# A change to a kernel

A Trainium2 kernel in Tile. Each change is traced through the code before it is run; then its result is given, and at the end why.

## The inputs

From the reference program:

~~~python
D_MODEL = 1024
BATCH = 1
SEQ = 512
DEPTH = 2
HEAD_DIM = 64
GROUP_HEADS = 4
GROUP_WIDTH = GROUP_HEADS * HEAD_DIM
N_GROUPS = 4
MIX_WIDTH = N_GROUPS * GROUP_WIDTH
BLOCK = 128
NEG_INF = -1e30
FOX_H = GROUP_HEADS
FOX_BIAS_INIT = 3.0
MLA_H = GROUP_HEADS
MLA_Q_RANK = D_MODEL // 4
MLA_KV_RANK = D_MODEL // 8
MLA_NOPE = HEAD_DIM
MLA_ROPE = HEAD_DIM // 2
MLA_V = HEAD_DIM
ROPE_THETA = 10000.0
SB_H = GROUP_HEADS
SWA_H = GROUP_HEADS
SWA_KV_H = 2
WINDOW = 128
D_FF = ((8 * D_MODEL + 767) // 768) * 256
ALPHA = (2.0 * DEPTH) ** 0.25
BETA = (8.0 * DEPTH) ** -0.25
SPLIT_SIZES = (
    FOX_H * HEAD_DIM, FOX_H * HEAD_DIM, FOX_H * HEAD_DIM, FOX_H,
    MLA_Q_RANK, MLA_KV_RANK, MLA_ROPE,
    SB_H * HEAD_DIM, SB_H * HEAD_DIM, SB_H * HEAD_DIM,
    SWA_H * HEAD_DIM, SWA_KV_H * HEAD_DIM, SWA_KV_H * HEAD_DIM,
)
IN_WIDTH = sum(SPLIT_SIZES)
MIX_WIDTH_2 = D_MODEL
DA_WIDTH = MIX_WIDTH_2 // 2
SC_WIDTH = MIX_WIDTH_2 // 4
DA_HEAD_DIM = 64
Q_BLOCK = 128
def setup_inputs(seed=0):
    out = dict(first_inputs(seed))
    for name, value in second_inputs(seed + 1).items():
        if name != "x":
            out[name + "_2"] = value
    return out
def setup_inputs(seed=0):
    import zlib
    import numpy as np
    out = dict(_drawn_inputs(seed))
    spreads = {}
    factors = {'fox_b_f': 26.392,
     'mla_g_q': 8.0,
     'mla_g_kv': 4.183,
     'swa_sinks': 3.68,
     'mix_g': 2.832,
     'ffn1_norm_2': 4.28,
     'lam_k1_2': 5.857,
     'lam_k2_2': 8.0,
     'subln_gain_2': 20.45,
     'lru_conv_b_2': 13.626,
     'lru_ba_2': 170.939,
     'lru_bx_2': 64.0,
     'ffn2_norm_2': 6.345,
     'final_norm_2': 21.102,
     'mix_norm_2': 3.077,
     'lru_wa_2': 3.109}
    for name, (base, spread) in spreads.items():
        noise = np.random.default_rng([zlib.crc32(name.encode()), seed]).standard_normal(out[name].shape)
        drawn = base * np.exp(spread * noise) if base else spread * noise
        out[name] = __import__('jax').numpy.asarray(drawn.astype(out[name].dtype))
    for name, factor in factors.items():
        out[name] = (out[name] * factor).astype(out[name].dtype)
    return out
~~~

## The kernel

This version passes the check below. Parts that the changes do not touch are left out, as marked.

~~~python
import math
from contextlib import ExitStack
import numpy as np
import concourse.bass as bass
import concourse.tile as tile
from concourse import mybir
from concourse._compat import with_exitstack
F32 = mybir.dt.float32
F32R = mybir.dt.float32r
BF16 = mybir.dt.bfloat16
I32 = mybir.dt.int32
AF = mybir.ActivationFunctionType
ALU = mybir.AluOpType
AX = mybir.AxisListType
P = 128
S = 512
D = 1024
ND = D // P
# ... lines 19 to 23 left out
NEG = -1e30
# ... lines 25 to 30 left out
def _constants():
# ... lines 32 to 36 left out
    anti = np.ascontiguousarray(ident[::-1])
# ... lines 38 to 40 left out
    alibi = np.where(band[:, None, :], -slopes[None, :, None] * dist[:, None, :], NEG).astype(np.float32)
# ... lines 42 to 44 left out
    cos, sin = np.cos(ang).T, np.sin(ang).T
    c32 = np.concatenate([cos, cos], 0)
    s32 = np.concatenate([-sin, sin], 0)
    sc = np.float32(96.0 ** -0.5)
    rope = np.concatenate([c32, s32, c32 * sc, s32 * sc], 0).astype(np.float32)
    sel = np.zeros((P, 4, P), np.float32)
    for h in range(4):
        sel[64 + h, h] = 1.0
        sel[96 + h, h] = 1.0
# ... lines 54 to 65 left out
    return {"c_causal": causal, "c_strict": strict, "c_ident": ident, "c_anti": anti,
            "c_alibi": alibi, "c_rope": rope, "c_sel": sel, "c_gate": gate, "c_oh": oh,
            "c_t5m": np.ascontiguousarray(t5m)}
@with_exitstack
def model_kernel(ctx: ExitStack, tc: tile.TileContext, A: dict, out: bass.AP, n1=DEPTH, n2=DEPTH):
    nc = tc.nc
    V, T, SC, G = nc.vector, nc.tensor, nc.scalar, nc.gpsimd
    gp = ctx.enter_context(tc.tile_pool(name="gp", bufs=1))
    wp = ctx.enter_context(tc.tile_pool(name="wp", bufs=1))
    tp = ctx.enter_context(tc.tile_pool(name="tp", bufs=1))
    sp = ctx.enter_context(tc.tile_pool(name="sp", bufs=3))
# ... lines 77 to 86 stand in the diff
        return pp.tile([P, 512], F32, tag="pv", bufs=1, name=name)
    def tmp(name="tmp"):
        return tp.tile([P, 512], F32, tag="tmp", bufs=6, name=name)
    pend = []
    def tick(us, run=False):
        for p in pend:
            p[0] -= us
        while run and pend and pend[0][0] <= 0:
            pend.pop(0)[1]()
    def later(us, fn, after=False):
        last = max([p[0] for p in pend], default=0.0)
        pend.append([last + us if after else max(us, last), fn])
    def flush():
        while pend:
            pend.pop(0)[1]()
    gp.tile([P, 96], F32, name="lead")
    sp.tile([P, 40], F32, name="foot", bufs=1)
    X = gp.tile([P, ND, S], F32, name="X")
    XH = gp.tile([P, ND, S], F32R, name="XH")
    XL = gp.tile([P, ND, S], F32R, name="XL")
# ... lines 107 to 111 left out
    def wchunk(w, r0, nkt, c0, ncol, split=True, parts=1, place=None):
        raw = wp.tile([P, 1056], F32, tag="raw", bufs=3, name="raw")
# ... lines 114 to 117 left out
        hv, lv = place if place is not None else wsplit(nkt, ncol)
        if place is None:
            SC.copy(hv, rv)
        for i in range(0, nkt, nkt // parts):
            ks = slice(i, i + nkt // parts)
            if place is not None:
                SC.copy(hv[:, ks], rv[:, ks])
            V.tensor_sub(lv[:, ks], rv[:, ks], hv[:, ks].bitcast(F32))
        return hv, lv
    def wsplit(nkt, ncol):
        hi = wp.tile([P, 1024], F32R, tag="whi", bufs=4, name="whi")
# ... lines 129 to 131 left out
    def mm3(ps, wh, wl, xh, xl, start, stop, us):
        T.matmul(ps, wh, xh, start=start, stop=False)
        T.matmul(ps, wh, xl, start=False, stop=False)
        T.matmul(ps, wl, xh, start=False, stop=stop)
        tick(us, True)
# ... lines 137 to 147 left out
    def rsqrt(ve, n, out=None):
# ... lines 149 to 156 left out
        for i in range(3):
            V.tensor_mul(q, y, y)
            V.tensor_mul(q, q, hv)
            V.scalar_tensor_tensor(y if i < 2 or out is None else out, q, 1.5, y, op0=ALU.add, op1=ALU.mult)
        return y if out is None else out
# ... lines 162 to 176 left out
        ps = pvt("wake")
# ... lines 178 to 227 left out
    identb = gp.tile([P, P], BF16, name="identb")
    masks = {nm: gp.tile([P, P], BF16, name=nm) for nm in ("c_causal", "c_strict")}
    def load_masks(ap_):
        raws = [ap_.tile([P, 512], F32, tag="PT", bufs=2, name="mraw")[:, :P] for _ in masks]
        for nm, raw in zip(masks, raws):
            G.dma_start(raw, A[nm])
        V.tensor_copy(identb, ident)
        for nm, raw in zip(masks, raws):
# ... lines 236 to 265 left out
    class Norm1:
# ... lines 267 to 271 left out
        def pair(self, q, ps):
            if q == 0:
                with tc.high_priority(offset=PRIO):
                    for t in range(2):
                        V.scalar_tensor_tensor(X[:, t], X[:, t], ALPHA, ps[t], op0=ALU.mult, op1=ALU.add)
                    V.tensor_add(SA, X[:, 0], X[:, 1])
                def stats():
                    st = pvt("st")
                    tok_sums(st, 0, SA, range(NB), qcol)
                    m0 = sp.tile([P, NB], F32, tag="m0", name="m0")
                    self.m0 = m0
                    def bc():
                        bp = sct()
                        for j in range(NB):
                            bcast(bp[:, j * P:(j + 1) * P], m0[:, j:j + 1])
                            tick(0.11)
                        with tc.high_priority(offset=PRIO):
                            for t in (2, 3, 0, 1, 4, 5, 6, 7):
                                if t < 2:
                                    V.tensor_sub(X[:, t], X[:, t], bp)
                                    self.square(t)
                                else:
                                    V.scalar_tensor_tensor(X[:, t], X[:, t], ALPHA, bp,
                                                           op0=ALU.mult, op1=ALU.subtract)
                                if t == 3 and self.then is not None:
                                    self.then()
                    with tc.high_priority(offset=PRIO):
                        V.tensor_copy(m0, st[:, :NB])
                    later(1.0, bc)
                later(2.0, stats)
                return
            for m in range(2):
                t = 2 * q + m
                V.tensor_add(X[:, t], X[:, t], ps[m])
                G.tensor_add(SA, SA, X[:, t])
                self.square(t)
        def bank(self, hh, t0, bank):
# ... lines 309 to 317 left out
        def half(self, hh, banks):
# ... lines 319 to 324 left out
            def stats():
# ... lines 326 to 328 left out
                with tc.high_priority(offset=PRIO):
                    nm = sp.tile([P, 2], F32, tag="nmean", name="nmean")
# ... lines 331 to 373 left out
            if hh and self.nxt is not None:
                later(0.0, self.rest)
    def out_pairs(w, nkt, hview, consume, qs):
        for q in qs:
            pq = [mmt("o"), mmt("o")]
            for k0 in range(0, nkt, 4):
                n = min(4, nkt - k0)
                wh, wl = wchunk(w, k0 * P, n, q * 256, 256)
                for m in range(2):
                    c = slice(m * P, (m + 1) * P)
# ... lines 384 to 387 left out
    def out_halves(w, nkt, hview, consume, qs, bank=None, ahead=False):
        want = [(q, k0) for q in qs for k0 in range(0, nkt, 4)]
        got = {}
        if ahead:
            got = {(q, k0): wchunk(w, k0 * P, 4, q * 256, 256) for q, k0 in want}
            return lambda: halves(nkt, hview, consume, qs, bank, w, want, got)
        halves(nkt, hview, consume, qs, bank, w, want, got)
    def halves(nkt, hview, consume, qs, bank, w, want, got):
        for hh in range(2):
            hs = slice(hh * HALF, (hh + 1) * HALF)
            banks = {q: mmt("oh") for q in qs}
# ... lines 399 to 401 left out
            seen = {q: 0 for q in qs}
            for q, k0 in order:
# ... lines 404 to 407 left out
                for m in range(2):
                    c = slice(m * P, (m + 1) * P)
                    for k in range(n):
                        hi, lo = hview(k0 + k)
                        first = seen[q] == 0
                        seen[q] += 1
                        mm3(banks[q][:, m * HALF:(m + 1) * HALF], wh[:, k, c], wl[:, k, c], hi[:, hs], lo[:, hs],
                            first, seen[q] == 2 * nkt, MH)
                if bank is not None and seen[q] == 2 * nkt:
                    bank(hh, 2 * q, banks[q])
            flush()
            consume(hh, [(2 * q, banks[q]) for q in qs])
    def half_units(units, between=None):
        res = []
        for hh in range(2):
            if hh:
                flush()
                if between is not None:
                    between()
            hs = slice(hh * HALF, (hh + 1) * HALF)
            banks = [mmt("hg"), mmt("hg")]
            for k in range(ND):
                for u in range(2):
                    wh, wl = units[u][k // 4]
                    for m in range(2):
                        c = slice(m * P, (m + 1) * P)
                        mm3(banks[u][:, m * HALF:(m + 1) * HALF], wh[:, k % 4, c], wl[:, k % 4, c],
                            XH[:, k, hs], XL[:, k, hs], k == 0 and m == 0, k == ND - 1 and m == 1, MH)
            res.append(banks)
        return res
    def half_group(w0, c0, w1, c1):
        ch = []
        for k0 in (0, 4):
            ch.append((wchunk(w0, k0 * P, 4, c0, 256, parts=PARTS), wchunk(w1, k0 * P, 4, c1, 256, parts=PARTS)))
        return half_units(list(zip(*ch)))
    def g_unit(w, c0, evac, ncol=256, bank=mmt, ch=None, parts=1):
        if ch is None:
            ch = [wchunk(w, k0 * P, 4, c0, ncol, parts=parts) for k0 in (0, 4)]
        yield from g_chunks(ch, evac, ncol, bank)
# ... lines 447 to 462 stand in the diff
                T.matmul(ps, XH[:, k, js], wh[:, k % 4], start=(k == 0), stop=False)
# ... lines 464 to 471 stand in the diff
    class Fill:
        def __init__(self, gens):
            self.gens, self.done, self.last, self.credit = list(gens), 0, 1000, 0.0
        def pull(self, last=1000):
            while self.gens and self.done < last:
                try:
                    return next(self.gens[0])
                except StopIteration:
                    self.gens.pop(0)
                    self.done += 1
            return None
        def fill(self, us):
            self.credit += us
            while self.credit > 0:
                c = self.pull(self.last)
                if c is None:
                    self.credit = 0
                    return
                self.credit -= c
# ... lines 491 to 496 stand in the diff
            HL = [fp.tile([P, 2, S], F32R, name=f"hl{p}") for p in range(NPAIR)]
            def evac(g, u, hi, lo, bcv, shape):
                def v(ap):
                    return ap.rearrange("p (m s) -> p m s", m=2) if shape == 2 else ap
                if bcv is not None:
                    gs, us = tmp("gs"), tmp("us")
                    V.tensor_mul(v(gs), v(g), bcv)
                    V.tensor_mul(v(us), v(u), bcv)
                    SC.activation(gs, gs, AF.Silu)
                    V.tensor_mul(us, gs, us)
                    h = us
                else:
                    gs, h = tmp("gs"), tmp("h")
                    SC.activation(gs, g, AF.Silu)
                    V.tensor_mul(h, gs, u)
                SC.copy(hi, v(h))
                V.tensor_sub(lo, v(h), hi.bitcast(F32))
            gnext = []
            for p in range(NPAIR):
                if p == 4 and mid is not None:
                    mid()
                if p == 0 and first_half:
                    if res is None:
                        res = half_group(gate, 0, up, 0)
                    if box is not None:
                        rms_later(box, 1.0)
                        drain(g_unit(gate, 256, lambda m, ps: gnext.append(ps), bank=sct))
                        flush()
                    for hh in range(2):
                        hs = slice(hh * HALF, (hh + 1) * HALF)
                        bcv = None
                        if box is not None:
                            bcv = BC[:, hs].unsqueeze(1).to_broadcast([P, 2, HALF])
                        evac(res[hh][0], res[hh][1], HH[p][:, :, hs], HL[p][:, :, hs], bcv, 2)
                    continue
                gps, gnext = gnext, []
                if not gps:
                    drain(g_unit(gate, p * 256, lambda m, ps: gps.append(ps), ch=ch[0] if p == 1 else None))
                if p == 0:
                    flush()
                def up_evac(m, ps):
                    evac(gps[m], ps, HH[p][:, m], HL[p][:, m], BC if box is not None else None, 1)
# ... lines 539 to 541 left out
            tail(down, 2 * NPAIR, hview)
# ... lines 543 to 549 left out
    class Step:
        def tr(self, ap_):
            n = len(self.kb)
            pt = ptt()
            for a in range(n):
                T.transpose(pt[:, a * P:(a + 1) * P], self.pr[:, a * P:(a + 1) * P], ident)
                tick(0.11)
            self.pts = ap_.tile([P, 512], F32, tag="PT", bufs=2, name="PT")
            pt_evac(self.pts[:, :n * P], pt[:, :n * P])
        def pvs(self):
            for a, j in enumerate(self.kb):
                T.matmul(self.pv_out(), self.pts[:, a * P:(a + 1) * P], self.vfn(j),
                         start=(a == 0), stop=(a == len(self.kb) - 1))
                tick(0.215)
            if self.fin is not None:
                self.fin()
    def run_steps(steps, ap_, fill, quota, lag=2):
        n = len(steps)
        live = []
# ... lines 569 to 578 left out
    def layer1(l):
        w_in = A["w_in"][l]
        with tc.tile_pool(name="at1", bufs=1) as ap_:
            O = [ap_.tile([P, NB, 256], F32, tag=f"O{g}", name=f"O{g}") for g in range(4)]
            rope = ap_.tile([P, S], F32, name="rope")
            sel = ap_.tile([P, 4, P], F32R, name="sel")
            bf = ap_.tile([P, 32], F32, name="bf")[:, 0:1]
            alibi = ap_.tile([P, 4, 256], BF16, name="alibi")
# ... lines 587 to 623 left out
            for k0 in range(0, ND, 2):
# ... lines 625 to 634 left out
                ks = slice(k0 % 4, k0 % 4 + 2)
# ... lines 636 to 695 left out
            CR = ap_.tile([P, S], F32R, name="CR")
# ... lines 697 to 713 left out
            fox = {}
            def fq_evac(m, ps):
                if m == 0:
                    fox["qk"] = ap_.tile([P, 4, S], F32, tag="qk", name="foxqk")
                SC.activation(fox["qk"][:, m], ps, AF.Copy, scale=0.125)
            def fk_evac(m, ps):
                V.tensor_copy(fox["qk"][:, 2 + m], ps)
# ... lines 721 to 726 left out
            late = {}
            def sq_evac(m, ps):
                if m == 0:
                    late["sqk"] = ap_.tile([P, 4, S], F32, tag="m1", name="sqk")
                SC.activation(late["sqk"][:, m], ps, AF.Copy, scale=0.125)
            def sk_evac(m, ps):
                V.tensor_copy(late["sqk"][:, 2 + m], ps)
            def sv_evac(j, ps):
                if j == 0:
                    late["sv"] = ap_.tile([P, NB, 256], F32, tag="m2", name="sv")
                SC.copy(late["sv"][:, j], ps)
            mla = {}
            def g_mla_w():
# ... lines 740 to 756 left out
                for j in range(NB):
                    js = slice(j * P, (j + 1) * P)
                    ps = mmt("mv")[:, :256].rearrange("p (h d) -> p h d", h=4)
                    T.matmul(ps, LH[:, 2, js], kvh[:, :, 64:128], start=True, stop=False)
                    T.matmul(ps, LH[:, 2, js], kvl[:, :, 64:128], start=False, stop=False)
                    T.matmul(ps, LL[:, 2, js], kvh[:, :, 64:128], start=False, stop=True)
                    tick(MH, True)
# ... lines 764 to 784 left out
            wd = {}
            def wq_evac(m, ps):
                if m == 0:
                    wd["qk"] = ap_.tile([P, 4, S], F32, tag="qk", name="wqk")
                SC.activation(wd["qk"][:, m], ps, AF.Copy, scale=0.125)
            def wkv_evac(m, ps):
                if m == 0:
                    for kv in range(2):
                        SC.copy(wd["qk"][0:64, 2 + kv], ps[64 * kv:64 * kv + 64])
                        V.tensor_copy(wd["qk"][64:128, 2 + kv], ps[64 * kv:64 * kv + 64])
                else:
                    vt = tmp("vt")
                    SC.copy(vt, ps)
                    def fn():
                        vp = ptt()
                        for j in range(NB):
                            T.transpose(vp[:, j * P:(j + 1) * P], vt[:, j * P:(j + 1) * P], ident)
                            tick(0.11)
                        wd["v"] = ap_.tile([P, 544], F32, tag="wv", name="wv")
                        V.tensor_copy(wd["v"][:, :S], vp)
                    later(1.0, fn)
            def norm_group(g):
                ss = sp.tile([P, NB], F32, tag="ss", name="ss")
                for i in range(NB):
                    jk = tmp("jk")
                    SC.activation(jk[:, :256], O[g][:, i], AF.Square, accum_out=ss[:, i:i + 1])
# ... lines 811 to 813 left out
                for i in range(NB):
                    V.tensor_scalar(O[g][:, i], O[g][:, i], r[:, i:i + 1], None, op0=ALU.mult)
            def turn_group(g, c):
                ps = (mmt if g else sct)("tg")
                for i in range(NB):
                    T.transpose(ps[:, i * P:(i + 1) * P], O[g][:, i, c * P:(c + 1) * P], ident)
                    tick(0.11)
                split_scaled(XH[:, 2 * g + c], XL[:, 2 * g + c], ps, col("mix_g", 8 * l + 2 * g + c))
            wo = {}
            w_o = A["w_o"][l]
            def xview(k):
                return XH[:, k], XL[:, k]
            def g_wo(q, ks, start, stop):
                for k in ks:
                    if (q, k // 4) not in wo:
                        wo[q, k // 4] = wchunk(w_o, (k // 4) * 512, 4, q * 256, 256)
                    wh, wl = wo[q, k // 4]
# ... lines 831 to 847 stand in the diff
                return pr["pv"][:, b * 256 + i * 64:b * 256 + (i + 1) * 64]
            def pv_all(pr, b):
                return pr["pv"][:, b * 256:(b + 1) * 256].rearrange("p (i d) -> p i d", i=NB)
            def soft_step(h, i, scores, kb, vfn, extra, hd, pr, b, Og, use_sink):
                def make():
                    st = Step()
                    if i == 0:
                        hd["rs"] = sp.tile([P, NB], F32, tag="rs", name="rs")
                        hd["nm"] = sp.tile([P, NB], F32, tag="nm", name="nm")
# ... lines 857 to 863 stand in the diff
                    st.pr = ap_.tile([P, 512], F32, tag="PR", bufs=4, name="PR")
                    SC.activation(st.pr[:, :nk], s[:, :nk], AF.Exp, bias=nm[:, i:i + 1], accum_out=rs[:, i:i + 1])
                    st.kb, st.vfn, st.fin = kb, vfn, None
                    st.pv_out = lambda: pv_place(pr, b, i)
                    if i == NB - 1:
                        def fin():
                            if use_sink:
                                V.tensor_scalar(nm, nm, sink[:, h:h + 1], None, op0=ALU.add)
                                SC.activation(nm, nm, AF.Exp)
                                V.tensor_add(rs, rs, nm)
                            ri = sp.tile([P, NB], F32, tag="ri", name="ri")
                            V.reciprocal(ri, rs)
                            V.tensor_tensor(Og[:, :, h * 64:(h + 1) * 64], pv_all(pr, b),
                                            ri.unsqueeze(2).to_broadcast([P, NB, 64]), ALU.mult)
                        st.fin = fin
                    return st
                return make
            sticks = [0]
            def stick_step(h, i, pr, b):
# ... lines 883 to 892 stand in the diff
                        om, cp = [ap_.tile([P, 3 * S], F32, tag=tg, name=nm_)[:, :544]
                                  for tg, nm_ in (("LH", "om2"), ("LL", "cp2"))]
                    else:
                        om, cp = [ap_.tile([P, 544], F32, tag=tg, bufs=1, name=tg) for tg in ("om", "cp")]
                    SC.activation(be[:, :nk], s[:, :nk], AF.Sigmoid)
                    SC.activation(om[:, :nk], s[:, :nk], AF.Sigmoid, scale=-1.0)
                    V.memset(cp[:, nk:nk + 1], 1.0)
                    V.tensor_tensor_scan(cp[:, 0:nk][:, ::-1], om[:, :nk][:, ::-1], om[:, :nk][:, ::-1], 1.0,
                                         ALU.mult, ALU.bypass)
                    V.tensor_mul(be[:, :nk], be[:, :nk], cp[:, 1:nk + 1])
                    st.pr, st.kb, st.fin = be, list(range(i + 1)), None
                    st.vfn = lambda j: late["sv"][:, j, h * 64:(h + 1) * 64]
                    st.pv_out = lambda: pv_place(pr, b, i)
                    if i == NB - 1:
# ... lines 907 to 914 stand in the diff
                hd, pr = {}, {}
                for i in range(NB):
                    nk = (i + 1) * P
                    def scores(h=h, i=i, nk=nk):
                        s = sct()
                        T.matmul(s[:, :nk], mla[h][0][:, i * P:(i + 1) * P], mla[h][1][:, :nk], start=True, stop=False)
                        tick(nk * 4 / 2400)
                        return s
                    steps.append(((0, 1, 3, 4)[h], soft_step(
                        h, i, scores, list(range(i + 1)), lambda j, h=h: mla["v"][:, j, h * 64:(h + 1) * 64],
                        lambda s, i=i: cmask(s, i, "c_causal"), hd, pr, 0, O[1], False)))
            for u in range(2):
                hds, pr = [{}, {}], {}
                for i in range(NB):
# ... lines 929 to 944 stand in the diff
                    for b in range(2):
                        steps.append((7, stick_step(2 * u + b, i, pr, b)))
            for u in range(2):
                hds, pr = [{}, {}], {}
# ... lines 949 to 969 stand in the diff
            wkv = g_unit(w_in, 2212, wkv_evac, parts=PARTS)
            for _ in range(8):
                next(wkv)
            flush()
            drain(gw)
            drain(g_mla_qk(0))
            for _ in range(4):
                next(wkv)
            fill = Fill([g_mla_qk(1), wkv, g_mla_qk(2), g_mla_qk(3),
# ... lines 979 to 981 left out
            limits = {0: 2, 4: 3, 8: 4, 12: 7, 32: 10, 48: 1000}
            quotas = {0: 1.5, 32: 1.75, 48: 0.9, 52: 0.35, 57: 0.5}
            at = {}
            def on(s, *fns):
                at.setdefault(s, []).extend(fns)
# ... lines 987 to 993 stand in the diff
            on(54, lambda: turn_group(3, 0), more(1, (2, 3), True))
            on(55, lambda: turn_group(3, 1), more(0, (6, 7), False), more(1, (6, 7), False))
            on(57, lambda: turn_group(2, 0))
            on(58, lambda: turn_group(2, 1), more(0, (4, 5), False), more(1, (4, 5), False))
            quo = [0]
            def quota(s):
                fill.last = limits.get(s, fill.last)
# ... lines 1001 to 1005 left out
            def ffn_chunk(i, u):
# ... lines 1007 to 1013 left out
                pre[u].append(wchunk((A["w_gate"], A["w_up"])[u][l], 512 * i, 4, 0, 256, parts=4,
                                     place=[x.rearrange("p (k c) -> p k c", c=256) for x in t]))
            for j, iu in enumerate(((0, 0), (0, 1), (1, 0), (1, 1))):
                on(59 + 2 * j, lambda iu=iu: ffn_chunk(*iu))
            run_steps(steps, ap_, fill, quota, LAG)
            norm_group(0)
            later(TG, lambda: turn_group(0, 0))
            later(0.0, lambda: turn_group(0, 1))
            fill.need(1000)
            flush()
            ln = Norm1(lambda t: col("ln1_g", 8 * l + t), lambda t: col("ln1_b", 8 * l + t))
# ... lines 1025 to 1032 stand in the diff
                for w in (A["w_gate"][l], A["w_up"][l]):
                    ch1.append([wchunk(w, k0 * P, 4, 256, 256) for k0 in (0, 4)])
            with tc.manual_schedule(engines={mybir.EngineType.DVE, mybir.EngineType.Activation}):
                last()
                res = half_units(pre, second_pair)
        nxt = None
# ... lines 1039 to 1041 left out
        def tail2(down, nkt, hview):
            out_pairs(down, nkt, hview, ln2.pair, (0, 1))
            out_halves(down, nkt, hview, ln2.half, (2, 3), ln2.bank)
# ... lines 1045 to 1049 left out
    def setup2():
        LQ = tmp("LQ").rearrange("p (a c) -> p a c", a=4)
        for i, nm in enumerate(("lam_q1_2", "lam_k1_2", "lam_q2_2", "lam_k2_2")):
            G.dma_start(LQ[:, i], A[nm].rearrange("l d -> (l d)").partition_broadcast(P))
# ... lines 1054 to 1089 left out
        def fn():
            ps = pvt()
            T.matmul(ps[:8, :384], rb, oh[:32, :384], start=True, stop=True)
# ... lines 1093 to 1095 left out
    def layer2(l):
        w_in = A["w_in_2"][l]
        box = {}
        def res_pair(nxt, scale):
            def f(q, ps):
                for m in range(2):
                    t = 2 * q + m
                    V.scalar_tensor_tensor(X[:, t], ps[m], scale, X[:, t], op0=ALU.mult, op1=ALU.add)
                    if nxt is not None:
# ... lines 1105 to 1112 left out
        def final_tail(down, nkt, hview):
# ... lines 1114 to 1121 left out
            def consume(hh, banks):
                hs = slice(hh * HALF, (hh + 1) * HALF)
                js = (2 * hh, 2 * hh + 1)
                bank = banks[0][1].rearrange("p (m s) -> p m s", m=2)
# ... lines 1126 to 1157 left out
        with tc.tile_pool(name="at2", bufs=1) as ap_:
            YH = ap_.tile([P, ND, S], F32R, name="YH")
            YL = ap_.tile([P, ND, S], F32R, name="YL")
            anti = ap_.tile([P, P], F32R, name="anti")
# ... lines 1162 to 1168 left out
            drain(g_unit(w_in, 0, lambda m, ps: keep.append(ps)))
# ... lines 1170 to 1209 left out
            for m in range(2):
                for which, bn in enumerate(("lru_ba_2", "lru_bx_2")):
                    ps = mmt("bd")
                    T.matmul(ps, bds[m, which], xr[m], start=True, stop=True)
                    tick(0.86, True)
# ... lines 1215 to 1218 left out
            for m in range(2):
                a = ap_.tile([P, S], F32, tag="PR0", bufs=3, name="a")
                SC.activation(a, g2[m, 0], AF.Exp, scale=nsp[:, 2 * l + m:2 * l + m + 1])
                lru.append(a)
            ps_ = []
            for m in range(2):
# ... lines 1225 to 1235 left out
                ps_.append(p)
            for m in range(2):
                SC.activation(ps_[m], ps_[m], AF.Sqrt)
            for m in range(2):
                p, ig = ps_[m], g2[m, 1]
# ... lines 1241 to 1270 left out
            T5 = {}
            def bias(h):
# ... lines 1273 to 1275 left out
                G.dma_start(traw, src)
                T5[h] = [ap_.tile([P, 2, 256], F32R, tag=tg, bufs=2, name=tg) for tg in ("TH", "TL")]
                SC.copy(T5[h][0], traw)
                G.tensor_sub(T5[h][1], traw, T5[h][0].bitcast(F32))
            bias(0)
            def da_step(h, i, a, hd):
# ... lines 1282 to 1307 stand in the diff
                        SC.activation(pa[:, :nk], s[:, :nk], AF.Exp, bias=nm[:, a, i:i + 1],
                                      accum_out=rs[:, a, i:i + 1])
                    if a == 0:
                        hd["p0"] = pa
                        return None
                    p0 = hd["p0"]
                    c = sp.tile([P, 1], F32, tag="cc", name="cc")
                    with tc.high_priority(offset=AFTER):
                        V.reciprocal(c, rs[:, 1, i:i + 1])
                        V.scalar_tensor_tensor(c, c, lamc[:, l:l + 1], rs[:, 0, i:i + 1], op0=ALU.mult, op1=ALU.mult)
                        V.scalar_tensor_tensor(p0[:, :nk], pa[:, :nk], c, p0[:, :nk], op0=ALU.mult, op1=ALU.subtract)
                    st.pr, st.kb, st.fin = p0, list(range(i + 1)), None
                    st.vfn = lambda j: v[:, j, h * P:(h + 1) * P]
                    def pv_out():
                        if "pv" not in hd:
                            hd["pv"] = pvt()
                        return hd["pv"][:, i * P:(i + 1) * P]
                    st.pv_out = pv_out
                    if i == NB - 1:
                        def fin():
# ... lines 1328 to 1330 left out
                            V.scalar_tensor_tensor(o, hd["pv"].rearrange("p (i d) -> p i d", i=NB), -1.0,
# ... lines 1332 to 1341 left out
                            def fn():
                                ps = ptt()
                                for i_ in range(NB):
                                    T.transpose(ps[:, i_ * P:(i_ + 1) * P], o[:, i_], ident)
                                    tick(0.11)
                                split_scaled(YH[:, h], YL[:, h], ps, col("subln_gain_2", l))
                            later(10.0, fn)
                        st.fin = fin
                    return st
                return make
            fill = Fill([g_unit(w_in, 1792, sc_c_evac), g_unit(w_in, 2048, sc_x_evac),
# ... lines 1353 to 1367 stand in the diff
                            yield MF
            live = []
# ... lines 1370 to 1375 stand in the diff
                if s < len(seq):
                    h, i, a = seq[s]
                    st = da_step(h, i, a, hds[h])()
                    if st is not None:
# ... lines 1380 to 1386 stand in the diff
                    tail.fill(0.75)
                if s >= 7 and s % 2 == 1 and (s - 7) // 2 < 16:
                    live[(s - 7) // 2].pvs()
            while tail.pull() is not None:
                pass
            drain(g_wo([0, 1, 2], False, False))
            flush()
            p2 = [sct("o"), sct("o")]
            def pair2(k0, first):
                wh, wl = wchunk(w_o, k0 * P, 4, 512, 256)
                for kk in range(4):
                    for m in range(2):
                        c = slice(m * P, (m + 1) * P)
                        mm3(p2[m], wh[:, kk, c], wl[:, kk, c], YH[:, k0 + kk], YL[:, k0 + kk],
                            first and kk == 0, not first and kk == 3, MF)
            pair2(4, True)
            drain(g_wo([3], False, True))
# ... lines 1404 to 1409 stand in the diff
            rms_later(box)
        tail = final_tail if l == n2 - 1 else ffn_tail(lambda t: col("ffn1_norm_2", 8 * (l + 1) + t))
        ffn(A["ffn2_gate_2"][l], A["ffn2_up_2"][l], A["ffn2_down_2"][l], box, False, tail)
    if not n1:
        load_columns()
        with tc.tile_pool(name="xin", bufs=1) as xp_:
# ... lines 1416 to 1423 left out
    if n2 and not n1:
        setup2()
        for t in range(ND):
# ... lines 1427 to 1432 left out
    if not n2:
        for j in range(NB):
            for hh in range(2):
                ps = mmt("fin")
                for t in range(4):
                    T.transpose(ps[:, t * P:(t + 1) * P], X[:, 4 * hh + t, j * P:(j + 1) * P], ident)
# ... lines 1439 to 1448 left out
def kernel(**inputs):
# ... lines 1450 to 1457 left out
    for name, a in arrays.items():
        aps[name] = nc.dram_tensor(name, a.shape, mybir.dt.from_np(a.dtype), kind="ExternalInput").ap()
    out = nc.dram_tensor("out", (1, S, D), F32, kind="ExternalOutput").ap()
# ... lines 1461 to 1464 left out
~~~

## The check

Each version is built for the chip and then run in the instruction-level simulator with its race detector on. The run must end, and the outputs must be finite and agree with the reference within bounds. A version can fail by a data race, a semaphore race, a deadlock, NaN or inf, wrong values, a read of memory that it has not written, or a refusal by the build. The simulator fills memory that was never written with NaN and refuses most reads of bytes that still belong to an earlier tile. Tile gives a tile its slot at its first write; tiles of one tag take their slots in the order in which the code first writes them, while other ready work may be reordered; a deadlock over slots is found when the kernel is built.

## Change 1, to the kernel above

~~~diff
--- before.py
+++ after.py
@@ -77,10 +77,33 @@
     pp = ctx.enter_context(tc.tile_pool(name="pp", bufs=1, space=bass.MemoryType.PSUM))
     dp = ctx.enter_context(tc.tile_pool(name="dp", bufs=1, space=bass.MemoryType.DRAM))
     ctx.enter_context(tc.manual_schedule(engines={mybir.EngineType.PE}))
+    banks = {"mm": [0, 1, 2, 3], "sc": [4, 5]}
+    held = {}
+    def in_turn(kind, name):
+        i = next(i for i in banks[kind] if i not in held.values())
+        banks[kind].remove(i)
+        banks[kind].append(i)
+        t = pp.tile([P, 512], F32, tag=f"bank{i}", bufs=1, name=name)
+        last[0] = i
+        return t
+    last = [0]
+    def hold(key):
+        held[key] = last[0]
+    def let_go(*keys):
+        for key in keys:
+            del held[key]
     def mmt(name="mm"):
-        return pp.tile([P, 512], F32, tag="mm", bufs=4, name=name)
+        return in_turn("mm", name)
     def sct(name="sc"):
-        return pp.tile([P, 512], F32, tag="sc", bufs=2, name=name)
+        return in_turn("sc", name)
+    def more_scores():
+        assert not held and len(banks["mm"]) == 4
+        banks["sc"] += banks["mm"][2:]
+        del banks["mm"][2:]
+    def more_sums(first):
+        n = slice(0, 2) if first else slice(2, 4)
+        banks["mm"] = banks["sc"][n] + banks["mm"]
+        del banks["sc"][n]
     def ptt():
         return pp.tile([P, 512], F32, tag="pt", bufs=1, name="pt")
     def pvt(name="pv"):
@@ -447,16 +470,20 @@
     def g_chunks(ch, evac, ncol=256, bank=mmt):
         for m in range(ncol // P):
             ps = bank("u")
+            hold("unit")
             c = slice(m * P, (m + 1) * P)
             for k in range(ND):
                 wh, wl = ch[k // 4]
                 mm3(ps, wh[:, k % 4, c], wl[:, k % 4, c], XH[:, k], XL[:, k], k == 0, k == ND - 1, MF)
+                if k == ND - 1:
+                    let_go("unit")
+                    evac(m, ps)
                 yield MF
-            evac(m, ps)
     def g_unit_tok(w, c0, evac):
         ch = [wchunk(w, k0 * P, 4, c0, 256) for k0 in (0, 4)]
         for j in range(NB):
             ps = mmt("ut")[:, :256]
+            hold("unit")
             js = slice(j * P, (j + 1) * P)
             for k in range(ND):
                 wh, wl = ch[k // 4]
@@ -464,8 +491,10 @@
                 T.matmul(ps, XH[:, k, js], wl[:, k % 4], start=False, stop=False)
                 T.matmul(ps, XL[:, k, js], wh[:, k % 4], start=False, stop=(k == ND - 1))
                 tick(MH, True)
+                if k == ND - 1:
+                    let_go("unit")
+                    evac(j, ps)
                 yield MH
-            evac(j, ps)
     def drain(g):
         for _ in g:
             pass
@@ -491,6 +520,9 @@
         def need(self, n):
             while self.done < n and self.pull() is not None:
                 pass
+        def settle(self):
+            while held:
+                self.credit -= self.pull()
     def ffn(gate, up, down, box, first_half, tail, mid=None, res=None, ch=(None, None)):
         with tc.tile_pool(name="ffn", bufs=1) as fp:
             HH = [fp.tile([P, 2, S], F32R, name=f"hh{p}") for p in range(NPAIR)]
@@ -831,17 +863,28 @@
                     for m in range(2):
                         if start and k == ks[0]:
                             wo["ps", 2 * q + m] = mmt("o")
+                            hold(2 * q + m)
                         c = slice(m * P, (m + 1) * P)
                         mm3(wo["ps", 2 * q + m], wh[:, k % 4, c], wl[:, k % 4, c], XH[:, k], XL[:, k],
                             start and k == ks[0], stop and k == ks[-1], MF)
                         yield MF
-            def pair_scores(nk, pr, b, ops):
-                if b == 0:
-                    pr["s"] = [sct(), sct()]
-                    for b_ in range(2):
-                        T.matmul(pr["s"][b_][:, :nk], *ops(b_), start=True, stop=False)
-                    tick(nk * 8 / 2400)
-                return pr["s"][b]
+            def pair_scores(pr, b, i, groups, widths, ops, extra):
+                if b == 0 and i == groups[0][0]:
+                    for g in groups:
+                        bank, off = [sct(), sct()], 0
+                        for j in g:
+                            for b_ in range(2):
+                                pr["s", j, b_] = bank[b_][:, off:off + widths[j]]
+                                T.matmul(pr["s", j, b_], *ops(b_, j), start=(j == g[0]), stop=False)
+                            tick(widths[j] * 4 / 2400 + 0.2)
+                            off += widths[j]
+                    for g in groups:
+                        for j in g:
+                            for b_ in range(2):
+                                extra(pr["s", j, b_], b_, j, j == g[-1])
+                return pr["s", i, b]
+            def together(i):
+                return [(0, 1)] if i < 2 else [(2,), (3,)]
             def pv_place(pr, b, i):
                 if "pv" not in pr:
                     pr["pv"] = pvt()
@@ -857,7 +900,8 @@
                     rs, nm = hd["rs"], hd["nm"]
                     nk = len(kb) * P
                     s = scores()
-                    extra(s)
+                    if extra is not None:
+                        extra(s)
                     V.tensor_reduce(nm[:, i:i + 1], s[:, :nk], axis=AX.X, op=ALU.max, negate=True)
                     if use_sink:
                         V.tensor_tensor(nm[:, i:i + 1], nm[:, i:i + 1], nsink[:, h:h + 1], ALU.min)
@@ -883,10 +927,10 @@
                 def make():
                     st = Step()
                     nk = (i + 1) * P
-                    s = pair_scores(nk, pr, b, lambda c: (
-                        late["sqk"][64 * c:64 * c + 64, h // 2, i * P:(i + 1) * P],
-                        late["sqk"][64 * c:64 * c + 64, 2 + h // 2, :nk]))
-                    cmask(s, i, "c_strict")
+                    s = pair_scores(pr, b, i, together(i), [P, 2 * P, 3 * P, 4 * P], lambda c, j: (
+                        late["sqk"][64 * c:64 * c + 64, h // 2, j * P:(j + 1) * P],
+                        late["sqk"][64 * c:64 * c + 64, 2 + h // 2, :(j + 1) * P]),
+                        lambda s, c, j, last: cmask(s, j, "c_strict", last))
                     be = ap_.tile([P, 512], F32, tag="PR", bufs=4, name="be")
                     odd, sticks[0] = sticks[0] % 2, sticks[0] + 1
                     if odd:
@@ -907,8 +951,8 @@
                         st.fin = lambda: SC.copy(O[2][:, :, h * 64:(h + 1) * 64], pv_all(pr, b))
                     return st
                 return make
-            def cmask(s, i, nm):
-                T.matmul(s[:, i * P:(i + 1) * P], identb, masks[nm], start=False, stop=True)
+            def cmask(s, i, nm, last=True):
+                T.matmul(s[:, i * P:(i + 1) * P], identb, masks[nm], start=False, stop=last)
                 tick(0.11)
             steps = []
             for h in range(4):
@@ -929,16 +973,16 @@
                     for b in range(2):
                         h = 2 * u + b
                         kb = [i] if i == 0 else [i - 1, i]
-                        def scores(i=i, b=b, u=u, kb=kb, pr=pr):
-                            return pair_scores(len(kb) * P, pr, b, lambda c: (
-                                wd["qk"][64 * c:64 * c + 64, u, i * P:(i + 1) * P],
-                                wd["qk"][64 * c:64 * c + 64, 2 + u, kb[0] * P:(kb[-1] + 1) * P]))
-                        def extra(s, h=h, kb=kb):
-                            T.matmul(s[:, :len(kb) * P], identb, alibi[:, h, 256 - len(kb) * P:], start=False, stop=True)
+                        def extra(s, c, j, last, u=u):
+                            T.matmul(s, identb, alibi[:, 2 * u + c, 256 - min(j + 1, 2) * P:], start=False, stop=last)
                             tick(0.11)
+                        def scores(i=i, b=b, u=u, pr=pr, extra=extra):
+                            return pair_scores(pr, b, i, [(0, 1) if i < 2 else (2, 3)], [P] + [2 * P] * 3, lambda c, j: (
+                                wd["qk"][64 * c:64 * c + 64, u, j * P:(j + 1) * P],
+                                wd["qk"][64 * c:64 * c + 64, 2 + u, max(j - 1, 0) * P:(j + 1) * P]), extra)
                         steps.append((4, soft_step(
                             h, i, scores, kb, lambda j, u=u: wd["v"][:, j * P + u * 64:j * P + (u + 1) * 64],
-                            extra, hds[b], pr, b, O[3], True)))
+                            None, hds[b], pr, b, O[3], True)))
             for u in range(2):
                 pr = {}
                 for i in range(NB):
@@ -949,21 +993,22 @@
                 for i in range(NB):
                     for b in range(2):
                         h, nk = 2 * u + b, (i + 1) * P
-                        def scores(i=i, b=b, u=u, nk=nk, pr=pr):
-                            return pair_scores(nk, pr, b, lambda c: (
-                                fox["qk"][64 * c:64 * c + 64, u, i * P:(i + 1) * P],
-                                fox["qk"][64 * c:64 * c + 64, 2 + u, :nk]))
-                        def extra(s, h=h, i=i, nk=nk):
-                            T.matmul(s[:, :nk], sel[:, h], CR[:, :nk], start=False, stop=False)
+                        def extra(s, c, j, last, u=u):
+                            nk = (j + 1) * P
+                            T.matmul(s, sel[:, 2 * u + c], CR[:, :nk], start=False, stop=False)
                             tick(max(0.11, nk / 2400))
-                            cmask(s, i, "c_causal")
+                            cmask(s, j, "c_causal", last)
+                        def scores(i=i, b=b, u=u, pr=pr, extra=extra):
+                            return pair_scores(pr, b, i, [(i,)], [P, 2 * P, 3 * P, 4 * P], lambda c, j: (
+                                fox["qk"][64 * c:64 * c + 64, u, j * P:(j + 1) * P],
+                                fox["qk"][64 * c:64 * c + 64, 2 + u, :(j + 1) * P]), extra)
                         def values(j, h=h):
                             while len(fv_done) <= j:
                                 fill.pull()
                             return fv[:, j, h * 64:(h + 1) * 64]
                         steps.append((9, soft_step(
                             h, i, scores, list(range(i + 1)), values,
-                            extra, hds[b], pr, b, O[0], False)))
+                            None, hds[b], pr, b, O[0], False)))
             gw = g_mla_w()
             next(gw)
             drain(g_unit(w_in, 1956, wq_evac, parts=PARTS))
@@ -987,7 +1032,9 @@
             def more(q, ks, start):
                 return lambda: fill.gens.append(g_wo(q, ks, start, False))
             LAG = 3
+            on(15, fill.settle, more_scores)
             on(16 + LAG + 1, lambda: norm_group(1))
+            on(47, lambda: more_sums(False))
             on(32 + LAG + 1, lambda: norm_group(3))
             on(48 + LAG + 1, lambda: fill.need(10), flush, lambda: turn_group(1, 0), lambda: norm_group(2))
             on(53, lambda: turn_group(1, 1), more(0, (2, 3), True))
@@ -1025,8 +1072,9 @@
             ln.pace = True
             drain(g_wo(0, (0, 1), False, True))
             ln.pair(0, [wo["ps", 0], wo["ps", 1]])
+            let_go(0, 1)
             drain(g_wo(1, (0, 1), False, True))
-            ln.then = lambda: ln.pair(1, [wo["ps", 2], wo["ps", 3]])
+            ln.then = lambda: (ln.pair(1, [wo["ps", 2], wo["ps", 3]]), let_go(2, 3))
             last = out_halves(w_o, ND, xview, ln.half, (2, 3), ln.bank, ahead=True)
             ch1 = []
             def second_pair():
@@ -1282,26 +1330,35 @@
                 def make():
                     st = Step()
                     nk = (i + 1) * P
-                    nb_ = min(nk, 256)
                     if i == 2 and a == 0 and h < 3:
                         bias(h + 1)
                     if i == 0 and a == 0:
                         hd["rs"] = sp.tile([P, 2, NB], F32, tag="rs2", name="rs2")
                         hd["nm"] = sp.tile([P, 2, NB], F32, tag="nm2", name="nm2")
                     rs, nm = hd["rs"], hd["nm"]
-                    if a == 0:
-                        hd["s"] = [sct(), sct()]
-                        for b in range(2):
-                            ps_ = slice(64 * b, 64 * b + 64)
-                            T.matmul(hd["s"][b][:, :nk], q[ps_, h, i * P:(i + 1) * P], k[ps_, h, :nk],
-                                     start=True, stop=False)
-                        tick(nk * 8 / 2400)
-                        for b in range(2):
-                            for w in range(2):
-                                T.matmul(hd["s"][b][:, nk - nb_:nk], anti, T5[h][w][:, b, 256 - nb_:],
-                                         start=False, stop=(w == 1))
-                        tick(0.44)
-                    s = hd["s"][a]
+                    if a == 0 and i in (0, 2):
+                        groups = [(0, 1)] if i == 0 else [(2,), (3,)]
+                        for g in groups:
+                            bank, off = [sct(), sct()], 0
+                            for j in g:
+                                w = (j + 1) * P
+                                for b in range(2):
+                                    ps_ = slice(64 * b, 64 * b + 64)
+                                    hd["s", j, b] = bank[b][:, off:off + w]
+                                    T.matmul(hd["s", j, b], q[ps_, h, j * P:(j + 1) * P], k[ps_, h, :w],
+                                             start=(j == g[0]), stop=False)
+                                tick(w * 4 / 2400 + 0.2)
+                                off += w
+                        for g in groups:
+                            for j in g:
+                                w = (j + 1) * P
+                                n = min(w, 256)
+                                for b in range(2):
+                                    for t in range(2):
+                                        T.matmul(hd["s", j, b][:, w - n:], anti, T5[h][t][:, b, 256 - n:],
+                                                 start=False, stop=(t == 1 and j == g[-1]))
+                                tick(0.48)
+                    s = hd["s", i, a]
                     pa = ap_.tile([P, 512], F32, tag=f"PR{a}", bufs=3 - a, name="PR")
                     with tc.high_priority(offset=AFTER):
                         V.tensor_reduce(nm[:, a, i:i + 1], s[:, :nk], axis=AX.X, op=ALU.max, negate=True)
@@ -1353,15 +1410,16 @@
                          g_unit(w_in, 1536, sc_b_evac)])
             wo = {}
             w_o = A["w_out_2"][l]
-            def g_wo(ks, first, last):
+            def g_wo(ks, first, last, qs=(0, 1)):
                 for kk in ks:
-                    for q_ in range(2):
+                    for q_ in qs:
                         if (q_, kk // 4) not in wo:
                             wo[q_, kk // 4] = wchunk(w_o, (kk // 4) * 512, 4, q_ * 256, 256)
                         wh, wl = wo[q_, kk // 4]
                         for m in range(2):
                             if first and kk == ks[0]:
                                 wo["ps", 2 * q_ + m] = mmt("o")
+                                hold(2 * q_ + m)
                             c = slice(m * P, (m + 1) * P)
                             mm3(wo["ps", 2 * q_ + m], wh[:, kk % 4, c], wl[:, kk % 4, c], YH[:, kk], YL[:, kk],
                                 first and kk == ks[0], last and kk == ks[-1], MF)
@@ -1370,6 +1428,7 @@
             seq = [(h, i, a) for h in range(4) for i in range(NB) for a in range(2)]
             hds = [{} for _ in range(4)]
             tail = Fill([])
+            more_scores()
             for s in range(len(seq) + 8):
                 if s >= 6 and s % 2 == 0 and s // 2 - 3 < 16:
                     live[s // 2 - 3].tr(ap_)
@@ -1380,7 +1439,10 @@
                         live.append(st)
                 if s == 26:
                     fill.need(3)
-                    tail.gens.append(g_wo([6, 7, 4, 5], True, False))
+                    tail.gens.append(g_wo([6, 7, 4, 5], True, False, (0,)))
+                if s == len(seq):
+                    more_sums(True)
+                    tail.gens.append(g_wo([6, 7, 4, 5], True, False, (1,)))
                 if fill.gens:
                     fill.fill(1.2)
                 else:
@@ -1404,6 +1466,7 @@
             rp = res_pair(lambda t: col("ffn2_norm_2", 8 * l + t), 1.0)
             for q_ in range(2):
                 rp(q_, [wo["ps", 2 * q_], wo["ps", 2 * q_ + 1]])
+                let_go(2 * q_, 2 * q_ + 1)
             pair2(0, False)
             rp(2, p2)
             out_pairs(w_o, ND, lambda kk: (YH[:, kk], YL[:, kk]), rp, (3,))
~~~

### Trace

1. Hunks in order.
 - Banks: tags `mm` (4) and `sc` (2) become `bank0`..`bank5`, `bufs=1`, taken from rotating lists that skip `held`.
 - `g_chunks`, `g_unit_tok`: hold the bank, evacuate before the last yield.
 - `settle`: pulls until `held` is empty.
 - `g_wo`: holds keys 0..3.
 - `pair_scores`: several query blocks are written ahead, sometimes two in one bank. `cmask` gains `last`.
 - Stick, window and fox steps use it.
 - Hooks: `on(15, ...)`, `on(47, ...)`; `let_go` at the tail.
 - Layer 2: `da_step` packs scores, `g_wo` gets `qs`, `more_scores`/`more_sums(True)` move banks.

2. PSUM total. Six bank tags of [128, 512] F32 fill one 2 KiB bank each; `pt` and `pv` add two. That makes 8, the whole of PSUM and the same as 4+2+1+1 before.

3. Names. `last = [0]` lives in `model_kernel`. The `last` in `later`, in `layer1` and in `cmask` are locals or parameters of other functions, so `last[0] = i` reaches the list. `banks` in `halves` and `half_units` is local too. No clash in the printed lines.

4. Two blocks in one bank: does the second lose or gain data? Layer 2, `g=(0,1)`: j=0 writes columns 0:128 with `start=True`, j=1 writes 128:384 with `start=False`. The Trainium skill's page on PSUM says the first clears the bits of the whole bank over the written quadrants, and a later write without the flag overwrites where the bit is clear. Columns 128:384 are therefore overwritten, then both bias matmuls accumulate. No second start follows while the first block is open. Widths: 128+256=384 for blocks 0 and 1, 384 for block 2, 512 for block 3; the window pair (2,3) gives 256+256=512. All fit one bank.

5. Row tiles. `ops(0, j)` uses partitions 0:64 and `bank[0]`; `ops(1, j)` uses 64:128 and `bank[1]`. With j inside, each bank still sees only one half-height row tile. The masks use K=128 and follow all of them, as the bias matmuls do. Two row tiles never meet in one bank.

6. Slices. For the window, `s` is 128 wide at j=0 and 256 after; `alibi[:, 2*u+c, 256 - min(j+1,2)*P:]` has the same width; keys `max(j-1,0)*P:(j+1)*P` give 128, 256, 256, 256. For fox, `sel[:, 2*u+c]` equals old `h`. For `da_step`, `[:, w-n:]` is n wide against `256-n:`. `cmask` addresses `j*P:(j+1)*P` inside a slice of width (j+1)P. MLA keeps `last=True` and its own `extra`. The others pass None, and `if extra is not None` handles that.

7. Could the vector and scalar engines collide reading blocks 0 and 1 of one bank? Both blocks are one tile, and Tile serializes two engines on the same bank of one tensor; every PE write to it precedes both reads in the code. Closed by that tracking.

8. Four score banks at once, stick i=2: groups (2,) and (3,) call `sct` four times. List of four [A,B,C,D]: i=0 takes A,B; i=2 takes C,D, then A,B. Readers of A,B are the steps of i=0 and i=1, all emitted. Next head takes C,D (block 2, read), then A,B, C,D. No tile waits on a later read. `da_step` runs the same sequence. T5: `bias(h+1)` at i=2 takes the slot of head h-1, all of whose reads are emitted; T5[h] is still alive in the other one.

9. Step 15: can the assertion fail? `wkv` has four pulls of its second bank made before `Fill`, so `unit` may be held; `settle` pulls through `g_mla_qk(1)` if needed and then to k=7, where `let_go` empties `held`. `mm` has four entries. The eight pulls before that stop exactly at k=7 of m=0, with its bank released and evacuated. No other held unit is started meanwhile in the printed order.

10. Step 47: the list is [j2b0, j2b1, j3b0, j3b1], and `[2:4]` returns the block 3 banks to the front of `mm`. The hook's place relative to step 47's `make` is left out. A unit starting at once takes j3b0, read by step 46, already emitted. Fox then needs two banks per i from the two left, whose readers precede.

11. Do held banks exhaust `mm` in layer 1? `g_wo(0, (2,3))` is queued at 53 and makes four yields of MF, roughly 0.64 µs. At quota 0.35 per step (0.5 from 57), pulls fall at 53, 54, 56 and 58; `g_wo(1, ...)` begins about 59. The last `mmt` in `turn_group` is at 58, with only keys 0 and 1 held. `turn_group(0, c)` uses `sct`. Afterwards `let_go(0, 1)` frees two for `mmt("oh")` of hh=0, and `ln.then` runs before hh=1 asks for two more.

12. Layer 2 holds: `mm` has two banks. At s=26 `fill.need(3)` finishes the three units, then q 0 takes both. No printed `mmt` follows until s=32, where `more_sums(True)` moves `sc[0:2]`, head 3's block 2, read. The q 1 generator then takes those. `let_go` covers 0..3 after `rp`, so the second pass meets an empty `held`. `p2` takes the remaining two `sc` banks.

13. Fixed rotation against a free slot: `keep` in layer 2 keeps two `mm` banks without a hold. If three more `mmt` calls preceded its read, PE could wait on itself. The deciding lines are left out. In `ffn`, gate m0, m1, up m0, m1 rotate evenly over four, and `gnext` lies in `sc`.

14. Evacuation before the last yield only moves a read forward after its final matmul; `fv_done` fills no later than before.

15. The forecast is a pass. The riskiest new access is the `start=False` first write of block 1 beside block 0, closed by the whole-bank clear from block 0's start. The remaining doubt is a bank kept without a hold in unprinted lines, which would end as a deadlock.

Verdict before the run: it passes the check (chance of passing: 80 in 100).

### Result

The version passed the check. It also gave the right result on a Trainium2 chip.

## Why change 1 passed

A near version deadlocked:

~~~text
DeadlockException: Deadlock detected!
Tile tg_2398 (needed by I-2399, InstMatmult from kernel.py::842) is waiting for a slot of tag 'bank2' of pool 'pp' (bufs=1); all of that tag's slots are held by o_2309.
Tile whi_2760 (needed by I-2762, InstTensorCopy from kernel.py::134) is waiting for a slot of tag 'whi' (without tag= or offset=, a tile's tag is its name) of pool 'wp' (bufs=4); all of that tag's slots are held by whi_2305, whi_2463, whi_2575, whi_2670.
[cut]
~~~

From that version to this one (the hunks that bear on the fault; 8 others are left out):

~~~diff
--- before.py
+++ after.py
@@ -79,9 +79,18 @@
     ctx.enter_context(tc.manual_schedule(engines={mybir.EngineType.PE}))
     banks = {"mm": [0, 1, 2, 3], "sc": [4, 5]}
-    holding = [0]
+    held = {}
     def in_turn(kind, name):
-        i = banks[kind].pop(0)
+        i = next(i for i in banks[kind] if i not in held.values())
+        banks[kind].remove(i)
         banks[kind].append(i)
-        return pp.tile([P, 512], F32, tag=f"bank{i}", bufs=1, name=name)
+        t = pp.tile([P, 512], F32, tag=f"bank{i}", bufs=1, name=name)
+        last[0] = i
+        return t
+    last = [0]
+    def hold(key):
+        held[key] = last[0]
+    def let_go(*keys):
+        for key in keys:
+            del held[key]
     def mmt(name="mm"):
         return in_turn("mm", name)
@@ -513,5 +522,5 @@
                 pass
         def settle(self):
-            while holding[0]:
+            while held:
                 self.credit -= self.pull()
     def ffn(gate, up, down, box, first_half, tail, mid=None, res=None, ch=(None, None)):
@@ -855,4 +864,5 @@
                         if start and k == ks[0]:
                             wo["ps", 2 * q + m] = mmt("o")
+                            hold(2 * q + m)
                         c = slice(m * P, (m + 1) * P)
                         mm3(wo["ps", 2 * q + m], wh[:, k % 4, c], wl[:, k % 4, c], XH[:, k], XL[:, k],
~~~

The place most easily broken is a bank whose sum stays open across other requests. Each tag `bank{i}` has `bufs=1`, the rotation is fixed by the code, and `ctx.enter_context(tc.manual_schedule(engines={mybir.EngineType.PE}))` is set for PE. A new tile on an open bank then waits for a release that only later PE matmuls allow.

`g_wo` keeps such sums: `wo["ps", 2 * q + m] = mmt("o")` opens them, and `drain(g_wo(0, (0, 1), False, True))` closes them much later. In between, `turn_group` asks `mmt` for `tg`. The near version took `banks[kind].pop(0)` without regard to this. Its message says so: `tg_2398` waits for `bank2`, held by `o_2309`. The `whi_2760` line in the same message concerns weights queued behind; likely a consequence, as the rest is cut.

In this version `hold(2 * q + m)` records the bank, and `next(i for i in banks[kind] if i not in held.values())` passes over it. `let_go` comes after `ln.pair`, which reads the sums, so a later tile waits only for reads already issued. The rule comes from the code and the message: a rotating one-buffer bank may not be handed out while its holder still needs later PE work.

The trace in hindsight. Step 11 decided it, by counting held banks against the `mmt` calls of `turn_group`. It placed the second `g_wo` from an assumed MF of about 0.64 µs, whose value is left out. Step 12 holds for the printed lines: with `qs` `(0,)` the first `g_wo` takes only two banks, and `fill.need(3)` ends the units before it. Step 10 rested on the unprinted place of the hook, and step 13 on the unprinted reads of `keep`; the pass settles both against deadlock, for this version. Step 9 names the wrong unit: the MLA steps carry the counts `(0, 1, 3, 4)[h]`, and the steps of h=2 need three generators done, so `wkv`, the second in `fill`, is finished well before step 15. A unit open there is a later one; `settle` ends it all the same, so the conclusion of step 9 stands. The chip run also gave the right result.

To carry over. When tiles move from a shared tag with several buffers to a fixed rotation of one-buffer banks, list every tile kept open across other requests and check that the rotation skips its bank while its holder still needs later PE work.
